# A change to a kernel

A Trainium2 kernel in Tile. Each change is traced through the code before it is run; then its result is given, and at the end why.

## The inputs

From the reference program:

~~~python
D_MODEL = 1024
BATCH = 1
SEQ = 256
DEPTH = 2
CHUNK = 64
N_META = 16
META_PAD = CHUNK - N_META
HEAD_DIM = 64
A_HEADS = 8
IDX_HEADS = 8
IDX_DIM = 64
DSA_MAX_K = 256
A_QBLK = 64
B_HEADS = 8
B_VDIM = 2 * HEAD_DIM
C_HEADS = 8
C_KV_HEADS = 2
C_WINDOW = 128
C_WIN_CHUNKS = C_WINDOW // CHUNK
D_WIDTH = 512
POOL_WINDOWS = (2, 4, 8, 16)
D_GROUP = D_WIDTH // len(POOL_WINDOWS)
D_FF = 2816
EPS = 1e-6
NEG = -1e30
EVEN_SIZES = ([A_HEADS * HEAD_DIM] * 3 + [IDX_HEADS * IDX_DIM, IDX_DIM, IDX_HEADS]
              + [B_HEADS * HEAD_DIM] * 2 + [B_HEADS * B_VDIM] * 2)
EVEN_IN = sum(EVEN_SIZES)
EVEN_OUT = A_HEADS * HEAD_DIM + B_HEADS * B_VDIM
ODD_SIZES = [C_HEADS * HEAD_DIM, C_KV_HEADS * HEAD_DIM, C_KV_HEADS * HEAD_DIM, D_WIDTH]
ODD_IN = sum(ODD_SIZES)
ODD_OUT = C_HEADS * HEAD_DIM + D_WIDTH
N_EVEN = (DEPTH + 1) // 2
N_ODD = DEPTH // 2
kernel_name = "hybrid_streaming_dsa_retention_swa_pool"
_drawn_inputs = setup_inputs
def setup_inputs(seed: int = 0) -> dict:
    key = jax.random.key(seed)
    ks = jax.random.split(key, 21)
    f32 = jnp.float32
    nrm = lambda k, shape, fan: jax.random.normal(k, shape, f32) * fan ** -0.5
    gain = lambda k, shape: 1.0 + 0.05 * jax.random.normal(k, shape, f32)
    return {
        "x": jax.random.normal(ks[0], (BATCH, SEQ, D_MODEL), f32),
        "meta_tokens": jax.random.normal(ks[1], (N_META, D_MODEL), f32),
        "ffn1_norm": gain(ks[2], (DEPTH, D_MODEL)),
        "ffn1_w_in": nrm(ks[3], (DEPTH, D_MODEL, 2 * D_FF), D_MODEL),
        "ffn1_w_out": nrm(ks[4], (DEPTH, D_FF, D_MODEL), D_FF),
        "mix_norm": gain(ks[5], (DEPTH, D_MODEL)),
        "ffn2_norm": gain(ks[6], (DEPTH, D_MODEL)),
        "ffn2_w_in": nrm(ks[7], (DEPTH, D_MODEL, 2 * D_FF), D_MODEL),
        "ffn2_w_out": nrm(ks[8], (DEPTH, D_FF, D_MODEL), D_FF),
        "ev_w_in": nrm(ks[9], (N_EVEN, D_MODEL, EVEN_IN), D_MODEL),
        "ev_a_q_norm": gain(ks[10], (N_EVEN, HEAD_DIM)),
        "ev_a_k_norm": gain(ks[11], (N_EVEN, HEAD_DIM)),
        "ev_w_out": nrm(ks[12], (N_EVEN, EVEN_OUT, D_MODEL), EVEN_OUT),
        "od_w_in": nrm(ks[13], (N_ODD, D_MODEL, ODD_IN), D_MODEL),
        "od_c_q_norm": gain(ks[14], (N_ODD, HEAD_DIM)),
        "od_c_k_norm": gain(ks[15], (N_ODD, HEAD_DIM)),
        "od_c_sinks": 0.5 * jax.random.normal(ks[16], (N_ODD, C_HEADS), f32),
        "od_d_mix": nrm(ks[17], (N_ODD, len(POOL_WINDOWS), D_GROUP, D_GROUP), D_GROUP),
        "od_d_scale": gain(ks[18], (N_ODD, D_WIDTH)),
        "od_w_out": nrm(ks[19], (N_ODD, ODD_OUT, D_MODEL), ODD_OUT),
    }
def setup_inputs(seed=0):
    import zlib
    import numpy as np
    out = dict(_drawn_inputs(seed))
    spreads = {}
    factors = {'ev_a_q_norm': 8.0,
     'ev_a_k_norm': 8.0,
     'od_c_q_norm': 8.0,
     'od_c_k_norm': 8.0,
     'od_c_sinks': 8.0,
     'od_d_scale': 3.092}
    for name, (base, spread) in spreads.items():
        noise = np.random.default_rng([zlib.crc32(name.encode()), seed]).standard_normal(out[name].shape)
        drawn = base * np.exp(spread * noise) if base else spread * noise
        out[name] = __import__('jax').numpy.asarray(drawn.astype(out[name].dtype))
    for name, factor in factors.items():
        out[name] = (out[name] * factor).astype(out[name].dtype)
    return out
~~~

## The kernel

This version passes the check below.

~~~python
import math
from contextlib import ExitStack
import numpy as np
import concourse.bass as bass
import concourse.tile as tile
from concourse import mybir
from concourse._compat import with_exitstack
F32 = mybir.dt.float32
F32R = mybir.dt.float32r
AF = mybir.ActivationFunctionType
OP = mybir.AluOpType
AX = mybir.AxisListType
D = 1024
T = 272
META = 16
SEQ = 256
KD = D // 128
FF = 2816
KF = FF // 128
EPS = 1e-6
NEG = -1e30
GONE = -3e38
EV_OFF = dict(aq=0, ak=512, av=1024, iq=1536, ik=2048, bq=2120, bk=2632, bv=3144, bg=4168)
OD_OFF = dict(cq=0, ck=512, cv=640, dx=768)
def _late_last_k(groups, kn, late):
    out = [(g, k) for g in groups[:late] for k in range(kn - 1)]
    out += [(g, kn - 1) for g in groups[:late]]
    out += [(g, k) for g in groups[late:] for k in range(kn)]
    return out
def order_ffn_in():
    return _late_last_k([(p, j) for j in range(KF) for p in range(2)], KD, 2)
def order_ffn_out():
    return [(m, k) for m in range(KD) for k in range(KF)]
EV_GROUPS = ([("ik", 0)] + [("iq", i) for i in range(4)] + [("ak", i) for i in range(4)]
             + [("aq", i) for i in range(4)] + [("av", i) for i in range(4)]
             + [("bk", i) for i in range(4)] + [("bq", i) for i in range(4)]
             + [("bg", i) for i in range(8)] + [("bv", i) for i in range(8)])
OD_GROUPS = ([("ck", 0), ("cv", 0)] + [("cq", i) for i in range(4)] + [("dx", i) for i in range(4)])
def order_ev_in():
    return _late_last_k(EV_GROUPS, KD, 2)
def order_od_in():
    return _late_last_k(OD_GROUPS, KD, 2)
def order_ev_out():
    a, b = range(4), range(4, 8)
    return ([(m, k) for m in a for k in range(4)] + [(m, k) for m in a for k in range(4, 11)]
            + [(m, 11) for m in a] + [(m, k) for m in b for k in range(12)])
def order_od_out():
    a, b = range(4), range(4, 8)
    return ([(m, k) for m in a for k in range(4, 8)] + [(m, k) for m in a for k in range(4)]
            + [(m, k) for m in b for k in (4, 5, 6, 7, 0, 1, 2, 3)])
PHASES = [("ffn_in", 0, 0), ("ffn_out", 0, 0), ("ev_in",), ("ev_out",), ("ffn_in", 1, 0), ("ffn_out", 1, 0),
          ("ffn_in", 0, 1), ("ffn_out", 0, 1), ("od_in",), ("od_out",), ("ffn_in", 1, 1), ("ffn_out", 1, 1)]
ORDERS = dict(ffn_in=order_ffn_in, ffn_out=order_ffn_out, ev_in=order_ev_in, ev_out=order_ev_out,
              od_in=order_od_in, od_out=order_od_out)
UNIT = 8
N_UNITS = sum(len(ORDERS[p[0]]()) for p in PHASES) // UNIT
def chunk_units():
    sizes, left = [1, 1], N_UNITS - 2
    while left:
        n = min(2, left)
        sizes.append(n)
        left -= n
    return sizes
class Weights:
    RAW, RING, AHEAD = 3, 6, 4
    def __init__(self, nc, pool, w):
        self.nc, self.pool, self.w = nc, pool, w
        self.sizes = chunk_units()
        self.first = [sum(self.sizes[:i]) for i in range(len(self.sizes))]
        self.chunk_of = [c for c, n in enumerate(self.sizes) for _ in range(n)]
        self.raw, self.parts = {}, {}
        self.loaded = self.split_to = self.i = 0
    def load(self, upto):
        while self.loaded < min(upto, len(self.sizes)):
            c = self.loaded
            n = self.sizes[c] * UNIT * 128
            t = self.pool.tile([128, 2 * UNIT * 128], F32, tag="raw", name="raw", bufs=self.RAW)
            ap = bass.AP(tensor=self.w.tensor, offset=self.w.offset + self.first[c] * UNIT * 128 * 128,
                         ap=[[n, 128], [1, n]])
            self.nc.sync.dma_start(t[:, :n], ap)
            self.raw[c] = t
            self.loaded += 1
    def split(self, upto):
        while self.split_to < min(upto, N_UNITS):
            u = self.split_to
            c = self.chunk_of[u]
            self.load(c + 1)
            o = (u - self.first[c]) * UNIT * 128
            src = self.raw[c][:, o:o + UNIT * 128]
            hi = self.pool.tile([128, UNIT * 128], F32R, tag="whi", name="whi", bufs=self.RING)
            lo = self.pool.tile([128, UNIT * 128], F32R, tag="wlo", name="wlo", bufs=self.RING)
            self.nc.scalar.activation(hi, src, AF.Copy)
            self.nc.vector.tensor_tensor(lo, src, hi.bitcast(F32), op=OP.subtract)
            self.parts[u] = (hi, lo)
            self.parts.pop(u - self.RING, None)
            if u == self.first[c] + self.sizes[c] - 1:
                self.raw.pop(c)
            self.split_to += 1
            self.load(c + self.RAW)
    def next(self):
        u, j = divmod(self.i, UNIT)
        if j == 0:
            self.split(u + self.AHEAD)
        self.i += 1
        hi, lo = self.parts[u]
        s = slice(j * 128, (j + 1) * 128)
        return hi[:, s], lo[:, s]
class Trunk:
    def __init__(self, tc, ctx, a, out):
        self.tc, self.nc, self.a, self.out = tc, tc.nc, a, out
        self.keep = ctx.enter_context(tc.tile_pool(name="keep", bufs=1))
        self.psum = ctx.enter_context(tc.tile_pool(name="psum", bufs=4, space=bass.MemoryType.PSUM))
        self.ring = ctx.enter_context(tc.tile_pool(name="ring", bufs=1))
        ctx.enter_context(tc.manual_schedule())
        self.w = Weights(self.nc, self.ring, a["w"])
        self.clock = 0
        self.tasks = []
    def spawn(self, gen):
        self.tasks.append([self.clock, gen])
    def run_tasks(self):
        for t in list(self.tasks):
            while t[1] is not None and t[0] <= self.clock:
                try:
                    t[0] = self.clock + max(1, next(t[1]) or 1)
                except StopIteration:
                    t[1] = None
                    self.tasks.remove(t)
    def tick(self):
        self.clock += 1
        self.run_tasks()
    def drain(self, done=lambda: False):
        while self.tasks and not done():
            self.tick()
    def bank(self, tag):
        return self.psum.tile([128, 512], F32, tag="bank", name=tag, bufs=8)
    def mmw(self, ps, hi, lo, start, stop):
        mm = self.nc.tensor.matmul
        wh, wl = self.w.next()
        mm(ps, wh, hi, start=start, stop=False)
        mm(ps, wh, lo, start=False, stop=False)
        mm(ps, wl, hi, start=False, stop=stop)
        self.tick()
    def rsqrt(self, out, mean, on=None):
        nc = self.nc
        on = on or nc.vector
        n = [128, out.shape[-1]]
        r0 = self.keep.tile([128, T], F32, tag="rs0", name="rs0", bufs=2)[:, :n[1]]
        u = self.keep.tile([128, T], F32, tag="rs1", name="rs1", bufs=2)[:, :n[1]]
        nc.scalar.activation(r0, mean, AF.Abs_reciprocal_sqrt, bias=self.eps)
        nc.vector.scalar_tensor_tensor(u, mean, EPS, r0, op0=OP.add, op1=OP.mult)
        if on is nc.vector:
            on.scalar_tensor_tensor(u, u, -0.5, r0, op0=OP.mult, op1=OP.mult)
            on.scalar_tensor_tensor(out, u, 1.5, r0, op0=OP.add, op1=OP.mult)
        else:
            on.tensor_tensor(u, u, r0, op=OP.mult)
            on.tensor_scalar(u, u, -0.5, 1.5, op0=OP.mult, op1=OP.add)
            on.tensor_tensor(out, u, r0, op=OP.mult)
    def prep_x(self, m, norm, c):
        nc = self.nc
        g = self.par[:, norm * KD + m:norm * KD + m + 1]
        hi = self.keep.tile([128, T], F32R, tag="xhi", name="xhi", bufs=KD)
        lo = self.keep.tile([128, T], F32R, tag="xlo", name="xlo", bufs=KD)
        nc.scalar.activation(hi[:, c], self.h[m][:, c], AF.Copy, scale=g)
        nc.vector.scalar_tensor_tensor(lo[:, c], self.h[m][:, c], g, hi[:, c].bitcast(F32),
                                       op0=OP.mult, op1=OP.subtract)
        self.x[m] = (hi, lo)
    def finish(self, m, ps, coef, norm, c):
        nc = self.nc
        h = self.h[m][:, c]
        nc.vector.scalar_tensor_tensor(h, ps, coef, h, op0=OP.mult, op1=OP.add)
        if norm is None:
            nc.sync.dma_start(self.out[m * 128:(m + 1) * 128, :], h)
            return
        self.prep_x(m, norm, c)
        if m == 0:
            self.acc = self.keep.tile([128, T], F32, tag="acc", name="acc", bufs=2)
            nc.gpsimd.tensor_tensor(self.acc[:, c], h, h, op=OP.mult)
        else:
            sq = self.keep.tile([128, T], F32, tag="sq", name="sq", bufs=2)
            nc.gpsimd.tensor_tensor(sq[:, c], h, h, op=OP.mult)
            nc.gpsimd.tensor_tensor(self.acc[:, c], self.acc[:, c], sq[:, c], op=OP.add)
    def norm_r(self, c):
        n = c.stop - c.start
        ps = self.bank("sd")[:, :n]
        if self.acc is None:
            for m in range(KD):
                self.nc.tensor.matmul(ps, self.ones_d, self.sq0[m], start=(m == 0), stop=(m == KD - 1))
        else:
            self.nc.tensor.matmul(ps, self.ones_d, self.acc[:, c], start=True, stop=True)
        r = self.keep.tile([128, T], F32, tag="r", name="r", bufs=2)
        self.rsqrt(r[:, c], ps)
        self.r = r
    def start(self):
        nc, a, keep = self.nc, self.a, self.keep
        self.par = keep.tile([128, a["par"].shape[1]], F32, name="par")
        nc.scalar.dma_start(self.par, a["par"])
        hall = keep.tile([128, KD, T], F32, name="h")
        for s in (slice(0, 2), slice(2, 8)):
            nc.scalar.dma_start(hall[:, s, :], a["h0"][:, s, :])
        self.h = [hall[:, m, :] for m in range(KD)]
        self.w.load(Weights.RAW)
        self.ident = keep.tile([128, 128], F32, name="ident")
        nc.scalar.dma_start(self.ident, a["ident"])
        self.eps = keep.tile([128, 1], F32, name="eps")
        nc.vector.memset(self.eps, EPS)
        self.ones_d = keep.tile([128, 128], F32, name="ones_d")
        nc.gpsimd.memset(self.ones_d, 1.0 / D)
        self.ones_v = keep.tile([128, 128], F32, name="ones_v")
        nc.gpsimd.memset(self.ones_v, 1.0 / 128)
        self.ones_h = keep.tile([128, 128], F32, name="ones_h")
        nc.gpsimd.memset(self.ones_h, 0.0)
        for s in (slice(0, 64), slice(64, 128)):
            nc.gpsimd.memset(self.ones_h[s, s], 1.0 / 64)
        self.x, self.sq0, self.acc = {}, [], None
    def first_x(self, tmp):
        c = slice(0, T)
        for m in range(KD):
            self.prep_x(m, 0, c)
            sq = tmp.tile([128, T], F32, tag="sq0", name="sq0", bufs=KD)
            self.nc.gpsimd.tensor_tensor(sq, self.h[m], self.h[m], op=OP.mult)
            self.sq0.append(sq)
    def ffn(self, c, next_norm, first=False):
        nc = self.nc
        with ExitStack() as es:
            hp = es.enter_context(self.tc.tile_pool(name="ffn", bufs=1))
            if first:
                self.first_x(hp)
            hid, banks = {}, {}
            def act(j, pg, pu):
                r = self.r[:, c]
                gr = hp.tile([128, T], F32, tag="gr", name="gr", bufs=2)
                ur = hp.tile([128, T], F32, tag="ur", name="ur", bufs=2)
                nc.vector.tensor_tensor(gr[:, c], pg, r, op=OP.mult)
                nc.vector.tensor_tensor(ur[:, c], pu, r, op=OP.mult)
                nc.scalar.activation(gr[:, c], gr[:, c], AF.Silu)
                yield 2
                nc.vector.tensor_tensor(ur[:, c], gr[:, c], ur[:, c], op=OP.mult)
                hi = hp.tile([128, T], F32R, tag="hhi", name="hhi", bufs=KF)
                lo = hp.tile([128, T], F32R, tag="hlo", name="hlo", bufs=KF)
                nc.scalar.activation(hi[:, c], ur[:, c], AF.Copy)
                yield 2
                nc.vector.tensor_tensor(lo[:, c], ur[:, c], hi[:, c].bitcast(F32), op=OP.subtract)
                hid[j] = (hi, lo)
            n = c.stop - c.start
            done = {}
            for (p, j), k in order_ffn_in():
                if (p, j) not in banks:
                    banks[p, j] = self.bank("mm")[:, :n]
                hi, lo = self.x[k]
                d = done[p, j] = done.get((p, j), 0) + 1
                self.mmw(banks[p, j], hi[:, c], lo[:, c], d == 1, d == KD)
                if p == 1 and d == KD:
                    if j == 0:
                        self.norm_r(c)
                    self.spawn(act(j, banks.pop((0, j)), banks.pop((1, j))))
            for m, k in order_ffn_out():
                if k == 0:
                    ps = self.bank("mm")[:, :n]
                while k not in hid:
                    self.tick()
                hi, lo = hid[k]
                self.mmw(ps, hi[:, c], lo[:, c], k == 0, k == KF - 1)
                if k == KF - 1:
                    self.finish(m, ps, 0.5, next_norm, c)
            self.drain()
    def evac(self, ps, pool, tag, bufs, c=slice(0, T)):
        t = pool.tile([128, T], F32, tag=tag, name=tag, bufs=bufs)
        self.nc.vector.tensor_tensor(t[:, c], ps, self.r[:, c], op=OP.mult)
        return t
    def head_norm(self, raw, gain, pool, tag, bufs, put, c=slice(0, T)):
        nc = self.nc
        sq = pool.tile([128, T], F32, tag="hn_sq", name="hn_sq", bufs=2)[:, c]
        nc.scalar.activation(sq, raw[:, c], AF.Square)
        yield 9
        ps = self.bank("sd")[:, :c.stop - c.start]
        nc.tensor.matmul(ps, self.ones_h, sq, start=True, stop=True)
        rr = pool.tile([128, T], F32, tag="hn_r", name="hn_r", bufs=2)[:, c]
        self.rsqrt(rr, ps, nc.gpsimd)
        yield 6
        t = pool.tile([128, T], F32, tag=tag, name=tag, bufs=bufs)
        nc.vector.scalar_tensor_tensor(t[:, c], raw[:, c], gain, rr, op0=OP.mult, op1=OP.mult)
        put(t)
    def to_tokens(self, raw, put):
        nc = self.nc
        yield 2
        ps = self.bank("sd")
        for i, n in ((0, 128), (1, 128), (2, 16)):
            nc.tensor.transpose(ps[:n, i * 128:(i + 1) * 128], raw[:, i * 128:i * 128 + n], self.ident)
        yield 1
        put(ps)
    def attend(self, pool, st, t, i, qT, kT, v_cols, bias, yhi, ylo, sink=None):
        nc = self.nc
        q0, nk = (META, 144) if t == 0 else (META + 128, T)
        s = pool.tile([128, 2, T], F32, tag="at_s", name="at_s", bufs=2)
        sm = pool.tile([128, 8], F32, tag="at_m", name="at_m", bufs=3)
        mx, neg, tot, inv = (sm[:, 2 * a:2 * a + 2] for a in range(4))
        pss = []
        for p in range(2):
            b = slice(64 * p, 64 * p + 64)
            ps = self.bank("sd")[:, :nk]
            nc.tensor.matmul(ps, qT[b, q0:q0 + 128], kT[b, :nk], start=True, stop=True)
            pss.append(ps)
        for p in range(2):
            nc.vector.tensor_tensor_reduce(s[:, p, :nk], pss[p], bias, 1.0, GONE, OP.add, OP.max, mx[:, p:p + 1])
        if sink is not None:
            nc.vector.tensor_tensor(mx, mx, sink, op=OP.max)
        nc.vector.tensor_scalar(neg, mx, -1.0, None, op0=OP.mult)
        yield 1
        for p in range(2):
            nc.scalar.activation(s[:, p, :nk], s[:, p, :nk], AF.Exp, bias=neg[:, p:p + 1],
                                 accum_out=tot[:, p:p + 1])
        if sink is not None:
            for p in range(2):
                nc.scalar.activation(mx[:, p:p + 1], sink[:, p:p + 1], AF.Exp, bias=neg[:, p:p + 1])
        yield 2
        if sink is not None:
            nc.vector.tensor_tensor(tot, tot, mx, op=OP.add)
        nc.vector.reciprocal(inv, tot)
        for p in range(2):
            nc.vector.tensor_scalar(s[:, p, :nk], s[:, p, :nk], inv[:, p:p + 1], None, op0=OP.mult)
        yield 3
        kts = [(0, 128), (1, nk - 128)] if t == 0 else [(0, 128), (1, 128), (2, 16)]
        pts = []
        for p in range(2):
            ps = self.bank("sd")
            for kt, n in kts:
                nc.tensor.transpose(ps[:n, kt * 128:(kt + 1) * 128], s[:, p, kt * 128:kt * 128 + n], self.ident)
            pt = pool.tile([128, 3 * 128], F32, tag="at_p", name="at_p", bufs=3)
            full = (len(kts) - 1) * 128
            nc.scalar.copy(pt[:, :full], ps[:, :full])
            nc.vector.tensor_copy(pt[:16, full:full + 128], ps[:16, full:full + 128])
            pts.append(pt)
        yield 4
        ps = self.bank("sd")[:, :128]
        for p in range(2):
            b = slice(64 * p, 64 * p + 64)
            for kt, n in kts:
                nc.tensor.matmul(ps[b, :], v_cols(kt, n, p), pts[p][:n, kt * 128:(kt + 1) * 128],
                                 start=(kt == 0), stop=(kt == len(kts) - 1))
        nc.scalar.activation(yhi[:, q0:q0 + 128], ps, AF.Copy)
        yield 1
        nc.vector.tensor_tensor(ylo[:, q0:q0 + 128], ps, yhi[:, q0:q0 + 128].bitcast(F32), op=OP.subtract)
        st["att"] += 1
    def even(self, next_norm):
        nc, a, c = self.nc, self.a, slice(0, T)
        with ExitStack() as es:
            mp = es.enter_context(self.tc.tile_pool(name="ev", bufs=1))
            tag = "ev_t"
            NB = 44
            msk = mp.tile([128, 144 + T], F32, name="msk")
            nc.gpsimd.dma_start(msk, a["adm"])
            adm = (msk[:, :144], msk[:, 144:])
            cau = mp.tile([128, T], F32, name="cau")
            nc.gpsimd.dma_start(cau, a["causal"])
            gq8 = mp.tile([128, 1], F32, name="gq8")
            nc.vector.tensor_scalar(gq8, self.par[:, 48:49], 0.125, None, op0=OP.mult)
            gk = self.par[:, 49:50]
            vA = mp.tile([128, 3, 512], F32, name="vA")
            st = dict(att=0, ret=0, vA=0, iq=0, silu=0)
            got = {n: {} for n in ("iq", "ak", "aq", "bk", "bq", "bg", "y")}
            for i in range(12):
                got["y"][i] = None
            def y_tile(i):
                if got["y"][i] is None:
                    hi = mp.tile([128, T], F32R, tag=tag, name="yhi", bufs=NB)
                    lo = mp.tile([128, T], F32R, tag=tag, name="ylo", bufs=NB)
                    got["y"][i] = (hi, lo)
                return got["y"][i]
            def put_vA(i):
                def put(ps):
                    s = slice(i * 128, (i + 1) * 128)
                    nc.scalar.copy(vA[:, 0:2, s], ps[:, :256].rearrange("p (t d) -> p t d", t=2))
                    nc.vector.tensor_copy(vA[:16, 2, s], ps[:16, 256:384])
                    st["vA"] += 1
                return put
            bias = []
            def indexer():
                ikw, ik2 = st["ikw"], st["ik2"]
                iws, sc = [], []
                yield 8
                for t in range(2):
                    q0 = META + 128 * t
                    ps = self.bank("sd")[:, :128]
                    nc.tensor.transpose(ps, ikw[:, q0:q0 + 128], self.ident)
                    iw = mp.tile([128, 8], F32, tag="iw", name="iw", bufs=2)
                    nc.vector.tensor_scalar(iw, ps[:, 64:72], float(8 ** -0.5 * 64 ** -0.5), None, op0=OP.mult)
                    iws.append(iw)
                    sc.append(mp.tile([128, T], F32, tag="isc", name="isc", bufs=2))
                    yield 1
                for hd in range(8):
                    while hd // 2 not in got["iq"]:
                        yield 1
                    b = slice(64 * (hd % 2), 64 * (hd % 2) + 64)
                    kk = ikw if hd % 2 == 0 else ik2
                    for t in range(2):
                        q0, nk = META + 128 * t, (144, T)[t]
                        ps = self.bank("sd")[:, :nk]
                        nc.tensor.matmul(ps, got["iq"][hd // 2][b, q0:q0 + 128], kk[b, :nk], start=True, stop=True)
                        rl = mp.tile([128, T], F32, tag="irl", name="irl", bufs=3)[:, :nk]
                        nc.scalar.activation(rl, ps, AF.Relu)
                        yield 2
                        prev = adm[t] if hd == 0 else sc[t][:, :nk]
                        nc.vector.scalar_tensor_tensor(sc[t][:, :nk], rl, iws[t][:, hd:hd + 1], prev,
                                                       op0=OP.mult, op1=OP.add)
                m8 = [mp.tile([128, 8], F32, tag="m8", name="m8", bufs=2) for _ in range(2)]
                for rd in range(8):
                    for t in range(2):
                        nc.vector.max(m8[t], sc[t][:, :(144, T)[t]])
                    yield 2
                    for t in range(2):
                        v = sc[t][:, :(144, T)[t]]
                        nc.vector.match_replace(v, m8[t], v, GONE)
                    yield 3
                for t in range(2):
                    v = sc[t][:, :(144, T)[t]]
                    nc.vector.tensor_scalar(v, v, -2e38, NEG, op0=OP.is_ge, op1=OP.mult)
                    bias.append(v)
            def meta_attend():
                n = META
                s = mp.tile([n, 8, n], F32, tag="ms", name="ms", bufs=1)
                sm = mp.tile([n, 3, 8], F32, tag="msm", name="msm", bufs=1)
                for p in range(2):
                    ps = self.bank("sd")[:n, :4 * n]
                    b = slice(64 * p, 64 * p + 64)
                    for i in range(4):
                        nc.tensor.matmul(ps[:, i * n:(i + 1) * n], got["aq"][i][b, :n], got["ak"][i][b, :n],
                                         start=True, stop=True)
                    h = slice(4 * p, 4 * p + 4)
                    ps3 = ps.rearrange("p (h k) -> p h k", h=4)
                    nc.vector.tensor_reduce(sm[:, 0, h], ps3, AX.X, OP.max)
                    nc.vector.tensor_tensor(s[:, h], ps3, sm[:, 0, h].to_broadcast([n, 4, n]), op=OP.subtract)
                nc.scalar.activation(s, s, AF.Exp)
                yield 5
                nc.vector.tensor_reduce(sm[:, 1], s, AX.X, OP.add)
                nc.vector.reciprocal(sm[:, 2], sm[:, 1])
                nc.vector.tensor_tensor(s, s, sm[:, 2].to_broadcast([n, 8, n]), op=OP.mult)
                yield 5
                ps = self.bank("sd")[:n, :8 * n]
                for hd in range(8):
                    nc.tensor.transpose(ps[:, hd * n:(hd + 1) * n], s[:, hd, :], self.ident[:n, :n])
                pt = mp.tile([n, 8 * n], F32, tag="mpt", name="mpt", bufs=1)
                nc.vector.tensor_copy(pt, ps)
                yield 5
                ps = self.bank("sd")
                for p in range(2):
                    for i in range(4):
                        hd, j = 2 * i + p, 4 * p + i
                        nc.tensor.matmul(ps[64 * p:64 * p + 64, i * n:(i + 1) * n], vA[:n, 0, hd * 64:(hd + 1) * 64],
                                         pt[:, j * n:(j + 1) * n], start=True, stop=True)
                for i in range(4):
                    hi, lo = y_tile(i)
                    v = ps[:, i * n:(i + 1) * n]
                    nc.scalar.activation(hi[:, :n], v, AF.Copy)
                    nc.vector.tensor_tensor(lo[:, :n], v, hi[:, :n].bitcast(F32), op=OP.subtract)
                st["att"] += 1
            def attention():
                while len(got["ak"]) < 4 or len(got["aq"]) < 4 or st["vA"] < 4:
                    yield 1
                self.spawn(meta_attend())
                while len(bias) < 2:
                    yield 1
                for t in range(2):
                    for i in range(4):
                        hi, lo = y_tile(i)
                        self.spawn(self.attend(
                            mp, st, t, i, got["aq"][i], got["ak"][i],
                            lambda kt, n, p, i=i: vA[:n, kt, (2 * i + p) * 64:(2 * i + p + 1) * 64],
                            bias[t], hi, lo))
                        yield (5, 8)[t]
            def rope(name, i, raw):
                tab = mp.tile([128, 2, T], F32, tag="tab", name="tab", bufs=3)
                nc.sync.dma_start(tab, a["tab"][:, 4 * (name == "bk") + i])
                sw = mp.tile([128, T], F32, tag="sw", name="sw", bufs=3)
                for q in range(4):
                    d = (q ^ 1) * 32
                    nc.sync.dma_start(sw[d:d + 32, :], raw[q * 32:(q + 1) * 32, :])
                t = mp.tile([128, T], F32, tag=tag, name=tag, bufs=NB)
                yield 10
                nc.gpsimd.tensor_tensor(t, raw, tab[:, 0], op=OP.mult)
                nc.gpsimd.tensor_tensor(sw, sw, tab[:, 1], op=OP.mult)
                nc.gpsimd.tensor_tensor(t, t, sw, op=OP.add)
                got[name][i] = t
            def retain(hd, raw):
                vb = mp.tile([128, 3, 128], F32, tag="vb", name="vb", bufs=2)
                yield 2
                ps = self.bank("sd")
                for i, n in ((0, 128), (1, 128), (2, 16)):
                    nc.tensor.transpose(ps[:n, i * 128:(i + 1) * 128], raw[:, i * 128:i * 128 + n], self.ident)
                nc.scalar.copy(vb[:, 0:2, :], ps[:, :256].rearrange("p (t d) -> p t d", t=2))
                nc.vector.tensor_copy(vb[:16, 2, :], ps[:16, 256:384])
                yield 1
                b = slice(64 * (hd % 2), 64 * (hd % 2) + 64)
                q, k = got["bq"][hd // 2], got["bk"][hd // 2]
                p1, p2 = self.bank("sd"), self.bank("sd")
                nc.tensor.matmul(p1[:, :T], k[b, 0:128], q[b, 0:T], start=True, stop=True)
                nc.tensor.matmul(p2[:, :144], k[b, 128:256], q[b, 128:T], start=True, stop=True)
                nc.tensor.matmul(p2[:16, 144:160], k[b, 256:T], q[b, 256:T], start=True, stop=True)
                s1 = mp.tile([128, T], F32, tag="rt1", name="rt1", bufs=2)
                s2 = mp.tile([128, 160], F32, tag="rt2", name="rt2", bufs=2)
                nc.vector.tensor_tensor(s1, p1[:, :T], cau, op=OP.mult)
                nc.vector.tensor_tensor(s2[:, :144], p2[:, :144], cau[:, :144], op=OP.mult)
                nc.vector.tensor_tensor(s2[:16, 144:160], p2[:16, 144:160], cau[:16, :16], op=OP.mult)
                yield 6
                y = self.bank("sd")[:, :T]
                nc.tensor.matmul(y, vb[:, 0, :], s1, start=True, stop=False)
                nc.tensor.matmul(y[:, 128:T], vb[:, 1, :], s2[:, :144], start=False, stop=False)
                nc.tensor.matmul(y[:, 256:T], vb[:16, 2, :], s2[:16, 144:160], start=False, stop=True)
                sq = mp.tile([128, T], F32, tag="hn_sq", name="hn_sq", bufs=2)
                nc.scalar.activation(sq, y, AF.Square)
                yield 5
                ps = self.bank("sd")[:, :T]
                nc.tensor.matmul(ps, self.ones_v, sq, start=True, stop=True)
                rr = mp.tile([128, T], F32, tag="hn_r", name="hn_r", bufs=2)
                self.rsqrt(rr, ps, nc.gpsimd)
                nc.gpsimd.tensor_tensor(rr, rr, got["bg"][hd], op=OP.mult)
                yield 6
                hi, lo = y_tile(4 + hd)
                yg = mp.tile([128, T], F32, tag="ryg", name="ryg", bufs=2)
                nc.vector.tensor_tensor(yg, y, rr, op=OP.mult)
                nc.scalar.activation(hi, yg, AF.Copy)
                yield 1
                nc.vector.tensor_tensor(lo, yg, hi.bitcast(F32), op=OP.subtract)
                st["ret"] += 1
            banks, done = {}, {}
            for (name, i), k in order_ev_in():
                g = (name, i)
                if g not in banks:
                    banks[g] = self.bank("mm")[:, :T]
                hi, lo = self.x[k]
                d = done[g] = done.get(g, 0) + 1
                self.mmw(banks[g], hi, lo, d == 1, d == KD)
                if d < KD:
                    continue
                if g == ("ik", 0):
                    self.norm_r(c)
                ps = banks.pop(g)
                raw = self.evac(ps, mp, tag, NB)
                if name == "ik":
                    st["ikw"] = raw
                    st["ik2"] = mp.tile([128, T], F32, name="ik2")
                    nc.vector.tensor_copy(st["ik2"][64:128, :], raw[0:64, :])
                    self.spawn(indexer())
                elif name == "iq":
                    got["iq"][i] = raw
                elif name in ("ak", "aq"):
                    self.spawn(self.head_norm(raw, gk if name == "ak" else gq8, mp, tag, NB,
                                              lambda t, n=name, i=i: got[n].__setitem__(i, t)))
                elif name == "av":
                    self.spawn(self.to_tokens(raw, put_vA(i)))
                    if i == 3:
                        self.spawn(attention())
                elif name in ("bk", "bq"):
                    self.spawn(rope(name, i, raw))
                elif name == "bg":
                    got["bg"][i] = raw
                else:
                    if not st["silu"]:
                        st["silu"] = 1
                        for n in range(8):
                            nc.scalar.activation(got["bg"][n], got["bg"][n], AF.Silu)
                    self.spawn(retain(i, raw))
            def ready(k):
                return st["att"] >= 9 if k < 4 else st["ret"] >= k - 3
            banks, done = {}, {}
            for m, k in order_ev_out():
                while not ready(k):
                    self.tick()
                if m not in banks:
                    banks[m] = self.bank("mm")[:, :T]
                hi, lo = got["y"][k]
                d = done[m] = done.get(m, 0) + 1
                self.mmw(banks[m], hi, lo, d == 1, d == 12)
                if d == 12:
                    self.finish(m, banks.pop(m), 1.0, next_norm, c)
            self.drain()
    def odd(self, next_norm):
        nc, a = self.nc, self.a
        c, cx = slice(0, T), slice(META, T)
        with ExitStack() as es:
            mp = es.enter_context(self.tc.tile_pool(name="od", bufs=1))
            tag, NB = "od_t", 20
            msk = mp.tile([128, 144 + T], F32, name="omsk")
            nc.gpsimd.dma_start(msk, a["oadm"])
            bias = (msk[:, :144], msk[:, 144:])
            dmix = mp.tile([128, 4, 128], F32, name="dmix")
            nc.gpsimd.dma_start(dmix, a["dmix"])
            gq8 = mp.tile([128, 1], F32, name="ogq8")
            nc.vector.tensor_scalar(gq8, self.par[:, 50:51], 0.125, None, op0=OP.mult)
            gk = self.par[:, 51:52]
            sinks = self.par[:, 56:64]
            vC = mp.tile([128, 3, 128], F32, name="vC")
            st = dict(att=0, vC=0)
            got = {n: {} for n in ("ck", "cq", "dx")}
            ys = []
            for i in range(8):
                ys.append((mp.tile([128, T], F32R, tag="oyhi", name="oyhi", bufs=8),
                           mp.tile([128, T], F32R, tag="oylo", name="oylo", bufs=8)))
            def put_vC(ps):
                nc.scalar.copy(vC[:, 0:2, :], ps[:, :256].rearrange("p (t d) -> p t d", t=2))
                nc.vector.tensor_copy(vC[:16, 2, :], ps[:16, 256:384])
                st["vC"] = 1
            def attention():
                for i in range(4):
                    while i not in got["cq"] or not got["ck"] or not st["vC"]:
                        yield 1
                    for t in range(2):
                        self.spawn(self.attend(
                            mp, st, t, i, got["cq"][i], got["ck"][0],
                            lambda kt, n, p: vC[:n, kt, p * 64:(p + 1) * 64],
                            bias[t], ys[i][0], ys[i][1], sinks[:, 2 * i:2 * i + 2]))
                        yield (5, 8)[t]
            def pool_mix(g, x):
                w, s, lo = 1, x, 0
                for lv in range(g + 1):
                    lo += w
                    n = mp.tile([128, T], F32, tag="pw", name="pw", bufs=4)
                    nc.gpsimd.tensor_tensor(n[:, lo:], s[:, lo:], s[:, lo - w:T - w], op=OP.add)
                    s, w = n, 2 * w
                yield 4 + 3 * g
                y = mp.tile([128, T], F32, tag="py", name="py", bufs=2)
                nc.vector.scalar_tensor_tensor(y[:, cx], s[:, cx], 1.0 / w, x[:, cx], op0=OP.mult, op1=OP.subtract)
                yield 1
                ps = self.bank("sd")[:, :SEQ]
                nc.tensor.matmul(ps, dmix[:, g, :], y[:, cx], start=True, stop=True)
                ds = self.par[:, 52 + g:53 + g]
                hi, lo_ = ys[4 + g]
                nc.scalar.activation(hi[:, cx], ps, AF.Copy, scale=ds)
                yield 1
                nc.vector.scalar_tensor_tensor(lo_[:, cx], ps, ds, hi[:, cx].bitcast(F32),
                                               op0=OP.mult, op1=OP.subtract)
                got["dx"][g] = 1
            banks, done = {}, {}
            for (name, i), k in order_od_in():
                g = (name, i)
                cc = cx if name == "cq" else c
                if g not in banks:
                    banks[g] = self.bank("mm")[:, :cc.stop - cc.start]
                hi, lo = self.x[k]
                d = done[g] = done.get(g, 0) + 1
                self.mmw(banks[g], hi[:, cc], lo[:, cc], d == 1, d == KD)
                if d < KD:
                    continue
                if g == ("ck", 0):
                    self.norm_r(c)
                ps = banks.pop(g)
                raw = self.evac(ps, mp, tag, NB, cc)
                if name in ("ck", "cq"):
                    self.spawn(self.head_norm(raw, gk if name == "ck" else gq8, mp, tag, NB,
                                              lambda t, n=name, i=i: got[n].__setitem__(i, t), cc))
                elif name == "cv":
                    self.spawn(self.to_tokens(raw, put_vC))
                    self.spawn(attention())
                else:
                    self.spawn(pool_mix(i, raw))
            banks, done = {}, {}
            for m, k in order_od_out():
                while (st["att"] < 2 * (k + 1)) if k < 4 else (k - 4 not in got["dx"]):
                    self.tick()
                if m not in banks:
                    banks[m] = self.bank("mm")[:, :SEQ]
                hi, lo = ys[k]
                d = done[m] = done.get(m, 0) + 1
                self.mmw(banks[m], hi[:, cx], lo[:, cx], d == 1, d == 8)
                if d == 8:
                    self.finish(m, banks.pop(m), 1.0, next_norm, cx)
            self.drain()
@with_exitstack
def trunk_kernel(ctx, tc, a, out):
    k = Trunk(tc, ctx, a, out)
    c, cx = slice(0, T), slice(META, T)
    k.start()
    k.ffn(c, 1, first=True)
    k.even(2)
    k.ffn(c, 3)
    k.ffn(c, 4)
    k.odd(5)
    k.ffn(cx, None)
def _pack_weights(inp):
    blocks = []
    for ph in PHASES:
        kind = ph[0]
        if kind.startswith("ffn"):
            w = inp[f"ffn{ph[1] + 1}_w_{kind[4:]}"][ph[2]]
        else:
            w = inp[kind.replace("_", "_w_")][0]
        for g, k in ORDERS[kind]():
            rows = w[k * 128:(k + 1) * 128]
            if kind == "ffn_in":
                p, j = g
                b = rows[:, p * FF + j * 128:p * FF + (j + 1) * 128]
            elif kind in ("ffn_out", "ev_out"):
                b = rows[:, g * 128:(g + 1) * 128]
            elif kind == "ev_in":
                o = EV_OFF[g[0]] + g[1] * 128
                if g[0] == "ik":
                    b = np.zeros((128, 128), w.dtype)
                    b[:, :72] = rows[:, o:o + 72]
                else:
                    b = rows[:, o:o + 128]
            elif kind == "od_in":
                if g[0] == "cq":
                    o = g[1] * 64
                    b = np.concatenate([rows[:, o:o + 64], rows[:, o + 256:o + 320]], axis=1)
                else:
                    o = OD_OFF[g[0]] + g[1] * 128
                    b = rows[:, o:o + 128]
            else:
                s = slice(g * 128, (g + 1) * 128)
                if k < 4:
                    b = np.concatenate([w[k * 64:k * 64 + 64, s], w[256 + k * 64:320 + k * 64, s]], axis=0)
                else:
                    b = rows[:, s]
            blocks.append(b)
    out = np.empty(len(blocks) * 128 * 128, blocks[0].dtype)
    o = i = 0
    for n in chunk_units():
        n *= UNIT
        dst = out[o * 16384:(o + n) * 16384].reshape(128, n, 128)
        for j in range(n):
            dst[:, j, :] = blocks[o + j]
        o += n
    return out
def _consts():
    pos = np.arange(T)
    inv = (np.float32(1.0) / (np.float32(10000.0) ** (np.arange(0, 64, 2, dtype=np.float32) / np.float32(64))))
    ang = (pos.astype(np.float32)[None, :] * inv.astype(np.float32)[:, None]).astype(np.float64)
    cos, sin = np.cos(ang), np.sin(ang)
    tab = np.zeros((128, 8, 2, T), np.float64)
    for h in range(8):
        lg = math.log1p(-2.0 ** (-5 - h))
        up, dn = np.exp(pos * lg), np.exp(-pos * lg) * 0.125
        i, b = h // 2, (h % 2) * 64
        for half, sign in ((0, -1.0), (32, 1.0)):
            r = slice(b + half, b + half + 32)
            tab[r, i, 0], tab[r, i, 1] = cos * up, sign * sin * up
            tab[r, 4 + i, 0], tab[r, 4 + i, 1] = cos * dn, sign * sin * dn
    adm = np.zeros((128, 144 + T), np.float32)
    adm[:64, 80:144] = NEG
    adm[:64, 144 + 208:] = NEG
    oadm = adm.copy()
    oadm[64:, 144 + 16:144 + 80] = NEG
    causal = (np.arange(T)[None, :] >= np.arange(128)[:, None]).astype(np.float32)
    return dict(tab=tab.astype(np.float32), adm=adm, oadm=oadm, causal=causal, ident=np.eye(128, dtype=np.float32))
def kernel(**inputs):
    import concourse.bacc as _bacc
    from concourse.bass_utils import run_bass_kernel_spmd as _run
    inp = {k: np.asarray(v) for k, v in inputs.items()}
    arrays = dict(w=_pack_weights(inp))
    h = np.concatenate([inp["meta_tokens"], inp["x"][0]], axis=0)
    arrays["h0"] = np.ascontiguousarray(h.T.reshape(KD, 128, T).transpose(1, 0, 2))
    par = np.zeros((128, 64), h.dtype)
    for n, (name, l) in enumerate((("ffn1_norm", 0), ("mix_norm", 0), ("ffn2_norm", 0),
                                   ("ffn1_norm", 1), ("mix_norm", 1), ("ffn2_norm", 1))):
        par[:, n * 8:(n + 1) * 8] = inp[name][l].reshape(8, 128).T
    for n, name in enumerate(("ev_a_q_norm", "ev_a_k_norm", "od_c_q_norm", "od_c_k_norm")):
        par[:64, 48 + n] = par[64:, 48 + n] = inp[name][0]
    par[:, 52:56] = inp["od_d_scale"][0].reshape(4, 128).T
    sk = inp["od_c_sinks"][0]
    for i in range(4):
        par[:, 56 + 2 * i] = sk[i]
        par[:, 57 + 2 * i] = sk[4 + i]
    arrays["par"] = par
    arrays["dmix"] = np.ascontiguousarray(inp["od_d_mix"][0].transpose(1, 0, 2))
    arrays.update(_consts())
    nc = _bacc.Bacc("TRN2", target_bir_lowering=False, num_devices=1)
    aps, feed = {}, {}
    for name, v in arrays.items():
        feed[f"in_{name}"] = v
        aps[name] = nc.dram_tensor(f"in_{name}", v.shape, mybir.dt.from_np(v.dtype), kind="ExternalInput").ap()
    out = nc.dram_tensor("out_0", (D, SEQ), F32, kind="ExternalOutput").ap()
    with tile.TileContext(nc) as tc:
        trunk_kernel(tc, aps, out)
    r = _run(nc, [feed], core_ids=[0])
    return np.ascontiguousarray(r.results[0]["out_0"].T)[None]
~~~

## The check

Each version is built for the chip and then run in the instruction-level simulator with its race detector on. The run must end, and the outputs must be finite and agree with the reference within bounds. A version can fail by a data race, a semaphore race, a deadlock, NaN or inf, wrong values, a read of memory that it has not written, or a refusal by the build. The simulator fills memory that was never written with NaN and refuses most reads of bytes that still belong to an earlier tile. Tile gives a tile its slot at its first write; tiles of one tag take their slots in the order in which the code first writes them, while other ready work may be reordered; a deadlock over slots is found when the kernel is built.

## Change 1, to the kernel above

~~~diff
--- before.py
+++ after.py
@@ -53,6 +53,7 @@
 ORDERS = dict(ffn_in=order_ffn_in, ffn_out=order_ffn_out, ev_in=order_ev_in, ev_out=order_ev_out,
               od_in=order_od_in, od_out=order_od_out)
 UNIT = 8
+POOL_UNITS = set(range(70, 107, 3))
 N_UNITS = sum(len(ORDERS[p[0]]()) for p in PHASES) // UNIT
 def chunk_units():
     sizes, left = [1, 1], N_UNITS - 2
@@ -89,8 +90,15 @@
             src = self.raw[c][:, o:o + UNIT * 128]
             hi = self.pool.tile([128, UNIT * 128], F32R, tag="whi", name="whi", bufs=self.RING)
             lo = self.pool.tile([128, UNIT * 128], F32R, tag="wlo", name="wlo", bufs=self.RING)
-            self.nc.scalar.activation(hi, src, AF.Copy)
-            self.nc.vector.tensor_tensor(lo, src, hi.bitcast(F32), op=OP.subtract)
+            eng = self.nc.gpsimd if u in POOL_UNITS else self.nc.vector
+            if u == 0:
+                h = UNIT * 64
+                for s in (slice(0, h), slice(h, 2 * h)):
+                    self.nc.scalar.activation(hi[:, s], src[:, s], AF.Copy)
+                    eng.tensor_tensor(lo[:, s], src[:, s], hi[:, s].bitcast(F32), op=OP.subtract)
+            else:
+                self.nc.scalar.activation(hi, src, AF.Copy)
+                eng.tensor_tensor(lo, src, hi.bitcast(F32), op=OP.subtract)
             self.parts[u] = (hi, lo)
             self.parts.pop(u - self.RING, None)
             if u == self.first[c] + self.sizes[c] - 1:
@@ -155,12 +163,15 @@
             on.tensor_tensor(u, u, r0, op=OP.mult)
             on.tensor_scalar(u, u, -0.5, 1.5, op0=OP.mult, op1=OP.add)
             on.tensor_tensor(out, u, r0, op=OP.mult)
-    def prep_x(self, m, norm, c):
+    def prep_x(self, m, norm, c, on_pool=False):
         nc = self.nc
         g = self.par[:, norm * KD + m:norm * KD + m + 1]
         hi = self.keep.tile([128, T], F32R, tag="xhi", name="xhi", bufs=KD)
         lo = self.keep.tile([128, T], F32R, tag="xlo", name="xlo", bufs=KD)
-        nc.scalar.activation(hi[:, c], self.h[m][:, c], AF.Copy, scale=g)
+        if on_pool:
+            nc.gpsimd.tensor_scalar(hi[:, c], self.h[m][:, c], g, None, op0=OP.mult)
+        else:
+            nc.scalar.activation(hi[:, c], self.h[m][:, c], AF.Copy, scale=g)
         nc.vector.scalar_tensor_tensor(lo[:, c], self.h[m][:, c], g, hi[:, c].bitcast(F32),
                                        op0=OP.mult, op1=OP.subtract)
         self.x[m] = (hi, lo)
@@ -182,20 +193,18 @@
     def norm_r(self, c):
         n = c.stop - c.start
         ps = self.bank("sd")[:, :n]
-        if self.acc is None:
-            for m in range(KD):
-                self.nc.tensor.matmul(ps, self.ones_d, self.sq0[m], start=(m == 0), stop=(m == KD - 1))
-        else:
-            self.nc.tensor.matmul(ps, self.ones_d, self.acc[:, c], start=True, stop=True)
+        self.nc.tensor.matmul(ps, self.ones_d, self.acc[:, c], start=True, stop=True)
         r = self.keep.tile([128, T], F32, tag="r", name="r", bufs=2)
         self.rsqrt(r[:, c], ps)
         self.r = r
     def start(self):
         nc, a, keep = self.nc, self.a, self.keep
+        hall = keep.tile([128, KD, T], F32, name="h")
         self.par = keep.tile([128, a["par"].shape[1]], F32, name="par")
+        nc.scalar.dma_start(hall[:, 0:1, :], a["h0"][:, 0:1, :])
         nc.scalar.dma_start(self.par, a["par"])
-        hall = keep.tile([128, KD, T], F32, name="h")
-        for s in (slice(0, 2), slice(2, 8)):
+        self.w.load(1)
+        for s in (slice(1, 4), slice(4, 8)):
             nc.scalar.dma_start(hall[:, s, :], a["h0"][:, s, :])
         self.h = [hall[:, m, :] for m in range(KD)]
         self.w.load(Weights.RAW)
@@ -211,22 +220,35 @@
         nc.gpsimd.memset(self.ones_h, 0.0)
         for s in (slice(0, 64), slice(64, 128)):
             nc.gpsimd.memset(self.ones_h[s, s], 1.0 / 64)
-        self.x, self.sq0, self.acc = {}, [], None
-    def first_x(self, tmp):
-        c = slice(0, T)
+        self.x, self.acc, self.r = {}, None, None
+    def first_x(self):
+        nc, c = self.nc, slice(0, T)
         for m in range(KD):
-            self.prep_x(m, 0, c)
-            sq = tmp.tile([128, T], F32, tag="sq0", name="sq0", bufs=KD)
-            self.nc.gpsimd.tensor_tensor(sq, self.h[m], self.h[m], op=OP.mult)
-            self.sq0.append(sq)
+            self.prep_x(m, 0, c, on_pool=m > 0)
+            if m in (1, 3):
+                self.w.split((m + 1) // 2)
+        def squares():
+            yield 2
+            for m in range(KD):
+                sq = self.keep.tile([128, T], F32, tag="acc" if m == 0 else "sq", name="sq", bufs=2)
+                nc.scalar.activation(sq, self.h[m], AF.Square)
+                if m == 0:
+                    self.acc = sq
+                else:
+                    nc.gpsimd.tensor_tensor(self.acc, self.acc, sq, op=OP.add)
+                yield 2
+        self.spawn(squares())
     def ffn(self, c, next_norm, first=False):
         nc = self.nc
         with ExitStack() as es:
             hp = es.enter_context(self.tc.tile_pool(name="ffn", bufs=1))
             if first:
-                self.first_x(hp)
-            hid, banks = {}, {}
+                self.first_x()
+            self.r = None
+            hid, banks, turn = {}, {}, [0]
             def act(j, pg, pu):
+                while self.r is None or turn[0] < j:
+                    yield 1
                 r = self.r[:, c]
                 gr = hp.tile([128, T], F32, tag="gr", name="gr", bufs=2)
                 ur = hp.tile([128, T], F32, tag="ur", name="ur", bufs=2)
@@ -238,6 +260,7 @@
                 hi = hp.tile([128, T], F32R, tag="hhi", name="hhi", bufs=KF)
                 lo = hp.tile([128, T], F32R, tag="hlo", name="hlo", bufs=KF)
                 nc.scalar.activation(hi[:, c], ur[:, c], AF.Copy)
+                turn[0] = j + 1
                 yield 2
                 nc.vector.tensor_tensor(lo[:, c], ur[:, c], hi[:, c].bitcast(F32), op=OP.subtract)
                 hid[j] = (hi, lo)
@@ -250,7 +273,7 @@
                 d = done[p, j] = done.get((p, j), 0) + 1
                 self.mmw(banks[p, j], hi[:, c], lo[:, c], d == 1, d == KD)
                 if p == 1 and d == KD:
-                    if j == 0:
+                    if j == (2 if first else 0):
                         self.norm_r(c)
                     self.spawn(act(j, banks.pop((0, j)), banks.pop((1, j))))
             for m, k in order_ffn_out():
~~~

### Trace

1. Hunks, in order.
   - `POOL_UNITS = set(range(70, 107, 3))`: a set of weight-unit numbers.
   - `split`: the `lo` subtraction goes to GpSimd for those units; unit 0 is split in two halves of 512 columns. Tags `raw`, `whi`, `wlo`.
   - `prep_x`: with `on_pool`, `hi` comes from `nc.gpsimd.tensor_scalar`. Tags `xhi`, `xlo`.
   - `norm_r`: the eight-matmul branch over `sq0` goes; only the `acc` matmul stays.
   - `start`: `hall` is declared first, its DMA is cut 0:1, 1:4, 4:8, and `self.w.load(1)` comes earlier.
   - `first_x`: early `split` calls, and a spawned `squares()` using tags `acc` and `sq` in `keep`.
   - `ffn`: `self.r = None`, a `turn` list, polling in `act`, and `norm_r` at j == 2 when `first`.

2. Which units are in `POOL_UNITS`? ffn_in has 22·2·8 = 352 blocks, or 44 units (0–43). ffn_out has 176, or 22 units (44–65). ev_in has 41 groups · 8 = 328, or 41 units (66–106). So 70, 73, …, 106 are all ev_in units. The GpSimd operands are `lo`, `src` and `hi.bitcast(F32)`, all in SBUF. The Trainium skill's PSUM page bars GpSimd from PSUM only, so these operands are legal. Elementwise work keeps each core on its own partitions.

3. Can the moved subtraction make a cycle? The slot of `raw` chunk c is freed by the last reads of that chunk. `self.load(c + self.RAW)` follows the subtraction in code. Take chunk 3: it is loaded after unit 1 (c = 1, `load(4)`) and takes the slot of chunk 0, whose reads belong to unit 0 and are already traced. A middle chunk c+3 is traced after the first unit of chunk c, when chunk c−1 has been used up; with three slots, chunk c+2 reused chunk c−1 in the same way. In `even` the GpSimd queue also holds the rope multiplies, which wait for `tab` and `sw` DMAs on the sync queue. Those DMAs come earlier in code, and the sync queue's waits on `raw` slots point at subtractions earlier still. Every edge points backward in code order, so no cycle closes.

4. Ring of `whi`/`wlo`, six slots. `next` at unit u calls `split(u + 4)`, so units u to u+3 are live and the slot reused for u+3 belonged to u−3, whose matmuls are traced. Do the early `split(1)` and `split(2)` change this? They make units 0 and 1 before the first `next`; then `split(4)` makes 2 and 3. The live count is still 4. At `split(1)` the chunk loaded by `self.w.load(1)` is in `self.raw[0]`, and `self.raw.pop(0)` follows both halves. Unit 0 writes columns 0–511 and 512–1023, so all 1024 are covered before `hi[:, s]` reads any of them. Closed.

5. Is `nc.gpsimd.tensor_scalar(hi[:, c], self.h[m][:, c], g, None, op0=OP.mult)` legal and right? All operands are SBUF; `g` is a [128,1] fp32 slice of `par`, and `par` is written by its DMA before. The form with None as second scalar occurs on VectorE with `inv[:, p:p + 1]`. Whether GpSimd accepts a pointer scalar the Trainium skill does not say; the instruction set is shared in shape, and nothing printed forbids it. Output `hi` is F32R, and `lo` is then h·g minus the stored `hi`. Thus whichever way GpSimd rounds to F32R, `lo` carries the remainder of what was stored. If GpSimd did not round at all, `lo` would be near zero and precision would drop. The tile is typed F32R, so the write converts as the other F32R writes do. A residual doubt stays here.

6. `start`. Declaring `hall` before `par` alters no size. Slices 0:1, 1:4, 4:8 cover all eight m. The wait on `hall` and `par` falls on their first readers. `self.w` exists from `__init__`. Nothing is unwritten.

7. `squares()` and `acc`. It is spawned at clock 0. At tick 1 it runs to the first `yield 2`, so m = 0 happens at clock 3, m = 1 at 5, …, m = 7 at 17. Is `self.acc` complete at `norm_r`? The order has 14 matmul groups for k < 7 of j = 0, then 2, then 8 each: (1,0) ends at 16, (1,1) at 32, (1,2) at 48. `norm_r` runs at 48, after all eight squares. For m = 0 the tile `acc` is fully written by `nc.scalar.activation(sq, self.h[m], AF.Square)`; then seven in-place GpSimd adds follow. `ones_d` holds 1/D, so one matmul over the sum gives the same mean as the eight removed ones. `sq` has two slots, each read by the next traced add, so reuse points backward. With j == 0 left in place the sum would have been cut at clock 16, before m = 7; the j == 2 condition avoids it.

8. PSUM banks, eight slots. Up to clock 48 there are six `mm` banks (j = 0, 1, 2, both p), unread. `norm_r` takes the 7th and (0,3) the 8th. (1,3) needs a free slot at its first matmul, traced at clock 56. When is (0,0) read? `act(0)` polls with `yield 1`; at clock 49 `self.r` is set, `turn[0]` is 0, and the `gr` and `ur` multiplies are traced. That is before 56, so the slot is free in order. (0,4), after clock 64, needs a slot too, and (1,0) is also read at 49. This is the tightest place, and it closes.

9. `turn` and the two-slot `gr`/`ur`. `act(0)`: multiplies at 49, `hi` at 51, `lo` at 53. At 51, after `act(0)` sets `turn[0] = 1` in the same task pass, `act(1)` starts with slot 1. At 53, in list order: `act(0)` traces its `lo`, the last read of `ur` slot 0; `act(1)` traces `hi` and sets turn 2; `act(2)` writes `gr` and `ur` slot 0. The write follows the last read. From j = 3 on, spawns are 16 clocks apart, so no overlap.

10. Later ffn calls. `self.r = None` falls after `self.drain()` of the prior phase. `norm_r` runs at j == 0, just before `spawn(act(0))`, and `acc` comes from `finish`. In `even` and `odd`, `norm_r` sets `self.r` before `evac`. `hid[j]` is always reached, since each act advances `turn`, so `while k not in hid` ends. In the last ffn `cx` selects columns 16–271 of `acc`, which odd's `finish` wrote.

11. Space: `sq0` (8 · 1088 bytes) leaves the ffn pool, and the other tags already existed at the same shapes. Nothing grows.

12. Weighing. No ordering, slot or value fault was found. The riskiest new access is the reuse of the PSUM banks from (1,3) on, with `act(0)` tracing its reads at clock 49. The remaining doubt is the GpSimd pointer scalar and its F32R output. The forecast is a pass.

Verdict before the run: it passes the check (chance of passing: 87 in 100).

### Result

The version passed the check.

## Why change 1 passed

A near version deadlocked:

~~~text
DeadlockException: Deadlock detected!
Tile gr_373 (needed by I-375, InstTensorTensor from kernel.py::255) is waiting for a slot of tag 'gr' (without tag= or offset=, a tile's tag is its name) of pool 'ffn' (bufs=2); all of that tag's slots are held by gr_363, gr_368.
Tile raw_489 (needed by I-490, InstDMACopy from kernel.py::81) is waiting for a slot of tag 'raw' (without tag= or offset=, a tile's tag is its name) of pool 'ring' (bufs=3); all of that tag's slots are held by raw_260, raw_320, raw_419.
If the tiles on a line above must be live at the same time, raise bufs= for their tag or give some of them another tag.
  line 793, in kernel: with tile.TileContext(nc) as tc:
~~~

From that version to this one:

~~~diff
--- before.py
+++ after.py
@@ -246,7 +246,7 @@
                 self.first_x()
             self.r = None
-            hid, banks = {}, {}
+            hid, banks, turn = {}, {}, [0]
             def act(j, pg, pu):
-                while self.r is None:
+                while self.r is None or turn[0] < j:
                     yield 1
                 r = self.r[:, c]
@@ -261,4 +261,5 @@
                 lo = hp.tile([128, T], F32R, tag="hlo", name="hlo", bufs=KF)
                 nc.scalar.activation(hi[:, c], ur[:, c], AF.Copy)
+                turn[0] = j + 1
                 yield 2
                 nc.vector.tensor_tensor(lo[:, c], ur[:, c], hi[:, c].bitcast(F32), op=OP.subtract)
~~~

The weakest place is the start of the first `ffn`. `if j == (2 if first else 0):` delays `norm_r` to clock 48, so `act(0)`, `act(1)` and `act(2)` can all find `self.r` set in one task pass, while `gr` and `ur` have `bufs=2`.

In the near version the wait was only `while self.r is None:`. All three therefore passed it in the task pass at clock 49 and each wrote `gr`. The third had no slot: the read that frees the first, `nc.vector.tensor_tensor(ur[:, c], gr[:, c], ur[:, c], op=OP.mult)`, stands after `yield 2` and is written at clock 51, later on the same vector engine. The message prints this: `gr_373`, needed by I-375, waits while `gr_363, gr_368` hold the tag. That these belong to `act(2)`, `act(0)` and `act(1)` is likely. The stuck `raw_489` is likely a consequence: the subtractions that free `raw` slots follow on the blocked engine.

`turn[0] < j` together with `turn[0] = j + 1` staggers the starts to 49, 51 and 53. At 53, `act(0)` writes its `lo`, the last read of its `ur`, before `act(2)` takes that slot, because `run_tasks` walks the tasks in spawn order. The rule, that a slot must be freed by work written before its next first write, is inferred from the message and the code, for work that stands on the same engine under `tc.manual_schedule()`, as in this kernel.

The trace in hindsight. Step 9 decided it: its clocks 49, 51 and 53 recount correctly and close the two-slot `gr`/`ur` reuse.

Step 3 is false in "A middle chunk c+3 is traced after the first unit of chunk c": `self.load(c + self.RAW)` stops at chunk c+2, which reuses the slot of chunk c−1.

Step 4 is false in "so all 1024 are covered before `hi[:, s]` reads any of them": the first pass of the loop reads columns 0–511 of `hi` before the second pass writes 512–1023, and it holds only that each half is written before its own read.

Step 8 is false in "This is the tightest place": bank (0,0) is read at 49 and (1,3) is first written at 56, but an `ur` slot is last read and rewritten in one pass at 53. Step 12 repeats that choice as the riskiest access.

Step 5 rested on a guess, "the instruction set is shared in shape". The pass shows that the build and the simulator accept the GpSimd pointer scalar and the F32R output, and that the result stays within bounds; no chip run is shown.

To carry over. When a change delays the value that several generator tasks wait for, count how many wake in one task pass against the `bufs` of the tags they write first, and check that each slot's last read is written before the next task takes it.
